# A change to a kernel

A Trainium2 kernel in raw Bass. Each change is traced through the code before it is run; then its result is given, and at the end why.

## The inputs

From the reference program:

~~~python
D_MODEL = 1024
BATCH = 1
SEQ = 1024
DEPTH = 1
N_MIXERS = 2
EPS = 1e-6
ATT_Q_HEADS = 16
ATT_KV_HEADS = 4
ATT_GROUP = ATT_Q_HEADS // ATT_KV_HEADS
ATT_HEAD_DIM = 64
WINDOW = 128
ATT_BLOCK = 128
REL_BUCKETS = 32
REL_MAX_DIST = 128
RET_HEADS = 4
RET_QK_DIM = D_MODEL // RET_HEADS
RET_V_DIM = 2 * RET_QK_DIM
RET_CHUNK = 128
ROPE_BASE = 10000.0
FFN_HIDDEN = -(-8 * D_MODEL // (3 * 256)) * 256
CHUNK = 64
N_MOD = 6
M_HEADS = 4
M_QK_DIM = 128
M_V_DIM = 256
M_QK_WIDTH = M_HEADS * M_QK_DIM
M_V_WIDTH = M_HEADS * M_V_DIM
CONV_WIDTH = 4
A_HEADS = 8
Q_LORA = 384
KV_LORA = 256
QK_NOPE = 128
QK_ROPE = 64
V_HEAD = 128
A_V_WIDTH = A_HEADS * V_HEAD
ROPE_THETA = 10000.0
Q_BLOCK = 128
N_BRANCHES = 2
IN_SIZES = (M_QK_WIDTH, M_QK_WIDTH, M_V_WIDTH, M_V_WIDTH, M_HEADS, M_HEADS,
            Q_LORA, KV_LORA, QK_ROPE, N_BRANCHES * D_MODEL)
D_IN = sum(IN_SIZES)
IN_SPLIT_POINTS = tuple(sum(IN_SIZES[:i + 1]) for i in range(len(IN_SIZES) - 1))
N_GROUPS = 4
def setup_inputs(seed=0):
    out = dict(first_inputs(seed))
    for name, value in second_inputs(seed + 1).items():
        if name != "x":
            out[name + "_2"] = value
    return out
def setup_inputs(seed=0):
    import zlib
    import numpy as np
    out = dict(_drawn_inputs(seed))
    spreads = {}
    factors = {'att_sink': 64.0,
     'mix_norm_pre': 3.931,
     'mix_norm_post': 2.864,
     'ffn_norm_pre': 2.675,
     'ffn_norm_post': 3.423,
     'mod_b_2': 3.458,
     'norm1_g_2': 8.0,
     'conv_b_2': 8.0,
     'igate_b_2': 64.0,
     'fgate_b_2': 7.545,
     'q_norm_g_2': 8.0,
     'kv_norm_g_2': 8.0,
     'w_uq_2': 3.751,
     'norm2_g_2': 5.39,
     'b_group_2': 7.762,
     'b_router_2': 8.0,
     'final_norm_g_2': 7.517}
    for name, (base, spread) in spreads.items():
        noise = np.random.default_rng([zlib.crc32(name.encode()), seed]).standard_normal(out[name].shape)
        drawn = base * np.exp(spread * noise) if base else spread * noise
        out[name] = __import__('jax').numpy.asarray(drawn.astype(out[name].dtype))
    for name, factor in factors.items():
        out[name] = (out[name] * factor).astype(out[name].dtype)
    return out
~~~

## The kernel

This version passes the check below. Parts that the changes do not touch are left out, as marked.

~~~python
from contextlib import ExitStack
import numpy as np
import concourse.bass as bass
from concourse import mybir
F32 = mybir.dt.float32
F32R = mybir.dt.float32r
I32 = mybir.dt.int32
U32 = mybir.dt.uint32
ACT = mybir.ActivationFunctionType
ALU = mybir.AluOpType
AX = mybir.AxisListType
P = 128
D = 1024
KD = D // P
# ... lines 15 to 19 left out
KF = FFN // P
KIB = 1024
BASE = 16512
X_AT = BASE
A_AT = X_AT + 32 * KIB
B_AT = A_AT + 64 * KIB
W_AT = B_AT + 64 * KIB
C_AT = W_AT + 24 * KIB
FREE_AT = C_AT + 4 * KIB
# ... lines 29 to 43 left out
    def place(self, name, shape, dt, at):
        return self.nc.alloc_sbuf_tensor_at(name, shape, dt, offset=at)
# ... lines 46 to 56 left out
        hi = self.place(name + "_w_hi", [P, 2, kw], F32R, at)
        lo = self.place(name + "_w_lo", [P, 2, kw], F32R, at + 8 * kw)
# ... lines 59 to 63 left out
class FirstWeights:
    def __init__(self, chip, name, w_dram, kw, hi, lo, raw=None):
        self.chip, self.w_dram, self.hi, self.lo = chip, w_dram, hi, lo
        self.raw = chip.place(name + "_first_raw", [P, kw], F32, FREE_AT + 5 * KIB)[:] if raw is None else raw
        self.arrived, self.hi_made = chip.sem(name + "_arrived"), chip.sem(name + "_first_hi")
    def end_sp(self, sp):
        sp.dma_start(self.raw, self.w_dram[0, :, :]).then_inc(self.arrived, 16)
# ... lines 71 to 73 left out
    def end_dve(self, dve):
# ... lines 75 to 79 left out
class NextProduct:
    EARLY = 6
    def __init__(self, chip, name, w_dram, w, halves, early=EARLY):
        self.early = early
        self.nc, self.w_dram, self.halves = chip.nc, w_dram, halves
        self.raw, self.hi, self.lo = (t[:, 0, :] for t in w)
        self.arrived, self.hi_made, self.lo_made = (chip.sem(f"{name}_next_{x}") for x in ("arrived", "hi_made", "lo_made"))
    def on_sp(self, sp):
        sp.dma_start(self.raw, self.w_dram[0, :, :]).then_inc(self.arrived, 16)
    def on_act(self, act):
# ... lines 90 to 96 left out
    def on_dve(self, dve):
        self.halves.subtract(dve, range(0, self.early))
class LaterModulation:
    TILES, SPLIT = 8, 5
    def __init__(self, chip, name, w_dram, cond_at, mod_at, places, cols=384, slots=1):
        self.chip, self.w_dram, self.cond_at, self.mod_at, self.COLS, self.slots = chip, w_dram, cond_at, mod_at, cols, slots
# ... lines 103 to 108 left out
        self.w_in = [chip.sem(f"{name}_w_in{u}") for u in range(slots)]
        self.summed, self.turned = (chip.sem(f"{name}_{x}") for x in ("summed", "turned"))
    def on_sp(self, sp, j, u):
        t = 2 * j + u
        sp.wait_ge(self.summed, KD * t + KD)
        if self.slots == 2:
            sp.dma_start(self.w[u][:].rearrange("p k n -> p (k n)"),
                         self.w_dram[ds(t), :, :].rearrange("s p n -> p (s n)")).then_inc(self.w_in[u], 16)
            return
        cut = self.SPLIT * self.COLS
        for w, part in zip(self.w, (slice(0, cut), slice(cut, KD * self.COLS))):
            sp.dma_start(w[:].rearrange("p k n -> p (k n)"),
                         self.w_dram[ds(t), :, part].rearrange("s p n -> p (s n)")).then_inc(self.w_in[0], 16)
    def start_sp(self, sp):
        sp.sem_inc(self.summed, KD * self.slots)
    def start_pe(self, pe):
        pe.sem_inc(self.turned, 2)
    def on_dve(self, dve, j, u):
        t = 2 * j + u
        made = KD * t + KD * self.slots
        acc = self.acc[u][:]
        if self.slots == 2:
            dve.wait_ge(self.w_in[u], 16 * j + 16)
        else:
            dve.wait_ge(self.w_in[0], 32 * t + 32)
        dve.wait_ge(self.turned, t + 1)
        for k in range(KD):
            if self.slots == 2:
                w = self.w[u][:, k, :]
            else:
                w = self.w[0][:, k, :] if k < self.SPLIT else self.w[1][:, k - self.SPLIT, :]
            c = self.chip.act_c[:, self.cond_at + k:self.cond_at + k + 1]
            if k == 0:
                dve.tensor_scalar(acc, w, c, None, ALU.mult).then_inc(self.summed, 1)
            else:
                dve.wait_ge(self.summed, made + k)
                dve.scalar_tensor_tensor(acc, w, c, acc, ALU.mult, ALU.add).then_inc(self.summed, 1)
    def turn(self, pe, t, slot):
        pe.wait_ge(self.summed, KD * t + KD + KD * self.slots)
# ... lines 148 to 152 left out
    def on_pe(self, pe, j, u):
# ... lines 154 to 160 left out
    def end_pe(self, pe):
        self.turn(pe, self.TILES - 1, 1)
    def end_dve(self, dve):
# ... lines 164 to 167 left out
def rstd_steps(chip, name, width, n, bank, summed, out):
# ... lines 169 to 171 left out
    def on_dve(dve):
        dve.wait_ge(root, 1)
        nc.vector.reciprocal(out[:], out[:]).then_inc(done, 1)
        dve.wait_ge(done, 1)
    def on_act(act):
# ... lines 177 to 179 left out
def norm_modulate(chip, name, xs, n_k, n, load_x=None, update=None, gain=None, scale_col=None, shift_col=None,
# ... lines 181 to 187 left out
    coef = chip.place(name + "_coef", [P, KD], F32, FREE_AT + 13 * KIB + 128)
# ... lines 189 to 205 left out
        engine.tensor_tensor(lo[:, k, :], full(k), hi[:, k, :].bitcast(F32), ALU.subtract).then_inc(q["lo"], 1)
# ... lines 207 to 210 left out
    with nc.Block() as block:
        @block.sync
        def _(sp):
            if beside:
                beside[0](sp)
            if load_x is not None:
                for u in range(4):
                    sp.dma_start(xs[:, 2 * u:2 * u + 2, :], load_x[:, 2 * u:2 * u + 2, :]).then_inc(x_in[u], 16)
# ... lines 219 to 276 left out
                    nc.vector.tensor_copy(coef[:, 0:n_k], gain).then_inc(q["coef"], 1)
# ... lines 278 to 280 left out
                    nc.vector.tensor_tensor(coef[:], chip.mod[:, y_gate[0]:y_gate[0] + KD], y_gate[1], ALU.mult).then_inc(q["coef"], 1)
# ... lines 282 to 321 left out
def gemm(chip, name, w_dram, n_m, n_k, hi, lo, n, banks_read, on_act=None, on_dve=None, on_pool=None,
         on_sp=None, on_pe=None, start=None, end=None, chunks=1, raw_at=None, halves=None, unroll=False, w=None, ahead=None,
         following=None, first_sp=None, second_sp=None):
    nc = chip.nc
    start, end = start or {}, end or {}
# ... lines 327 to 341 left out
    def pairs(engine, body, unroll=False):
# ... lines 343 to 352 left out
    with nc.Block() as block:
        @block.sync
        def _(sp):
# ... lines 356 to 361 left out
            def load(s, slot):
                sp.wait_ge(hi_made, s + 1)
                sp.wait_ge(lo_made, s + 1)
                sp.dma_start(w_raw[:, slot, :], w_dram[ds(s), :, :].rearrange("m p n -> p (m n)")).then_inc(w_in[slot], 16)
# ... lines 366 to 522 left out
def project(chip, name, w_dram, n_k, hi, lo, n, y, acc, post_gain, gate_col, chunks=1, raw_at=None, load_x=None, beside=None, halves=None,
            spill=None, other=None, w=None, unroll=False, first_sp=None, second_sp=None, following=None):
    nc = chip.nc
    sq = [chip.place(f"{name}_sq{u}", [P, n], F32, FREE_AT + (5 + 4 * u) * KIB) for u in range(2)]
    coef = chip.place(name + "_coef", [P, KD], F32, FREE_AT + 13 * KIB + 256)
    squared, added, copied, coef_made = (chip.sem(f"{name}_{x}") for x in ("squared", "added", "copied", "coef_made"))
    x_in = chip.sem(name + "_x_in")
    def start_sp(sp):
        sp.sem_inc(copied, 2)
        if beside:
            beside.start_sp(sp)
# ... lines 534 to 536 left out
    def end_dve(dve):
        dve.wait_ge(squared, KD + 1)
# ... lines 539 to 542 left out
    def end_pe(pe):
# ... lines 544 to 551 left out
    def on_pe(pe, j, u):
# ... lines 553 to 556 left out
    def end_sp(sp):
        if load_x is not None:
            sp.dma_start(chip.x[:], load_x).then_inc(x_in, 16)
            sp.wait_ge(x_in, 16)
    def start_act(act):
        if gate_col is not None:
            act.wait_ge(coef_made, 1)
    def on_act(act, j, u, sums, used, done):
        if following and 2 * j + u == KD - 1:
            act.wait_ge(used, done - 1)
            following.on_act(act)
        act.wait_ge(used, done)
        act.wait_ge(added, 2 * j + u + 1)
        nc.scalar.activation(sq[u][:], sums, ACT.Square).then_inc(squared, 1)
        if gate_col is None:
            nc.scalar.copy(tile_of(y, 2 * j + u), sums).then_inc(copied, 1)
        elif spill is None:
            nc.scalar.activation(tile_of(y, 2 * j + u), sums, ACT.Identity, scale=coef[:, ds(2 * j + u)]).then_inc(copied, 1)
        else:
            if j >= 1:
                act.wait_ge(y_sent[u], 16 * j)
            nc.scalar.activation(y_ring[u][:], sums, ACT.Identity, scale=coef[:, ds(2 * j + u)]).then_inc(copied, 1)
            act.wait_ge(copied, 2 * j + u + 3)
            act.dma_start(spill[2 * j + u, :, :], y_ring[u][:]).then_inc(y_sent[u], 16)
        if other:
            other.on_act(act, 2 * j + u)
# ... lines 583 to 590 stand in the diff
        if following and 2 * j + u == KD - 1:
            following.on_dve(dve)
        dve.wait_ge(squared, 2 * j + u + 1)
        dve.wait_ge(added, 2 * j + u + 1)
        nc.vector.tensor_tensor(acc[:], acc[:], sq[1 - u][:], ALU.add).then_inc(added, 1)
        if other:
            other.on_dve(dve, 2 * j + u)
    gemm(chip, name, w_dram, KD, n_k, hi, lo, n, lambda pe, j, u: pe.wait_ge(copied, 2 * j + u + 1),
         on_act=on_act, on_dve=on_dve, on_sp=beside and beside.on_sp, on_pe=on_pe,
         start={"act": start_act, "dve": start_dve, "sp": start_sp, "pe": start_pe},
         end={"sp": end_sp, "dve": end_dve, "pe": end_pe, "act": end_act},
         chunks=chunks, raw_at=raw_at, halves=halves, unroll=unroll or other is not None, w=w, following=following, second_sp=second_sp, first_sp=first_sp)
class Sevenths:
    EARLY = 7
    G_AT = A_AT + 32 * KIB
    FIRST_ORDER = ("gate_a", "gate_b")
    ORDER = ("sum2", "sum1", "sum3", "sum4", "up_b")
    def __init__(self, chip, w_dram, w_out_dram, w_out, y, y_acc, x_dram, g_dram, m2_dram, s0_dram):
        self.chip, self.nc, self.w_dram, self.y, self.y_acc, self.x_dram = chip, chip.nc, w_dram, y, y_acc, x_dram
        self.g_dram, self.m2_dram, self.s0_dram = g_dram, m2_dram, s0_dram
        place = chip.place
# ... lines 612 to 636 left out
        self.coef = place("fi_coef", [P, 2, KD], F32, FREE_AT + 18 * KIB)
        self.sq = two("sq", B_AT + 60 * KIB)
        self.sq_sum = place("fi_sq_sum", [P, HALF], F32, B_AT + 58 * KIB)
        self.w_out = w_out
# ... lines 641 to 671 left out
    def on_sp(self, sp, early):
        q = self.q
        def load_first(j):
            sp.dma_start(self.first_raw[j % 2][:].rearrange("p a n -> p (a n)"), self.w_dram[2 * j, :, :]).then_inc(self.first_in[j % 2], 16)
        def load(j):
            sp.dma_start(self.raw[j % 2][:].rearrange("p m a n -> p m (a n)"),
                         self.w_dram[2 * j:2 * j + 2, :, :].rearrange("m p n -> p m n")).then_inc(self.raw_in[j % 2], 16)
# ... lines 679 to 709 left out
        for j in range(KF - 1):
# ... lines 711 to 719 left out
            if j == 4:
                early.load(sp, lambda: sp.wait_ge(q["out_lo"], 1), (0,))
        return store
    def on_pe(self, pe):
        q, chip, mm_ = self.q, self.chip, self.nc.tensor.matmul
# ... lines 725 to 743 left out
        for half in range(2):
            mm_(chip.psum[:, 1 + half, :], chip.ones[:], self.y_acc[:, half * HALF:(half + 1) * HALF], start=True, stop=True)\
                .then_inc(q["y_summed"], 1)
        for k in range(KD):
            pe.wait_ge(q["squared"], k + 1)
            mm_(chip.psum[:, 3, :], chip.ones[:], self.sq[k % 2][:], start=(k == 0), stop=(k == KD - 1)).then_inc(q["used"], 1)
# ... lines 750 to 782 left out
    def on_act(self, act, early):
        q, nc, chip = self.q, self.nc, self.chip
# ... lines 785 to 845 left out
        for half in range(2):
            act.wait_ge(q["y_summed"], half + 1)
# ... lines 848 to 851 left out
        for k in range(KD):
# ... lines 853 to 855 left out
            act.activation(self.sq[k % 2][:], self.x(k, 0), ACT.Square).then_inc(q["squared"], 1)
# ... lines 857 to 862 left out
        for n in range(2 * KF + 1):
# ... lines 864 to 873 left out
            if 2 <= n <= 9:
                k = n - 2
                act.wait_ge(q["x_new"], KD + k + 1)
                if k == 0:
                    act.activation(self.sq_sum[:], self.x(0, 1), ACT.Square).then_inc(q["squared"], 1)
                else:
                    if k >= 3:
                        act.wait_ge(q["added"], k - 2)
                    act.activation(self.sq[k % 2][:], self.x(k, 1), ACT.Square).then_inc(q["squared"], 1)
# ... lines 883 to 891 left out
        for j in range(KF):
# ... lines 893 to 905 left out
            if j == 2:
                act.wait_ge(q["out_in"], 16)
                nc.scalar.copy(self.w_out[1][:, 0, :], self.out_raw[:]).then_inc(q["out_hi"], 1)
    def on_dve(self, dve, early):
        q, v, chip = self.q, self.nc.vector, self.chip
# ... lines 911 to 924 left out
        def update(k, half):
            n = 2 * KD * half + k
            if k >= 2:
                dve.wait_ge(q["x_new"], KD * half + k - 1)
# ... lines 929 to 931 left out
            v.tensor_tensor(self.x(k, half), self.x(k, half), self.t[k % 2][:], ALU.add).then_inc(q["x_new"], 1)
        def scaled(k, half):
            if k >= 2:
                dve.wait_ge(q["full_made"], KD * half + k - 1)
            v.tensor_tensor(self.t[k % 2][:], self.x(k, half), self.rstd[:], ALU.mult).then_inc(q["t_made"], 1)
# ... lines 937 to 1003 left out
        for n in range(2 * KF):
# ... lines 1005 to 1012 left out
            elif n <= 10:
                if n <= 8:
                    update(n - 1, 1)
                if n >= 4:
                    k = n - 3
                    dve.wait_ge(q["squared"], KD + k + 1)
                    if k >= 2:
                        dve.wait_ge(q["added"], k - 1)
                    v.tensor_tensor(self.sq_sum[:], self.sq_sum[:], self.sq[k % 2][:], ALU.add).then_inc(q["added"], 1)
# ... lines 1022 to 1091 left out
    def run(self, early):
        q = self.q
        with self.nc.Block() as block:
            @block.sync
            def _(sp):
# ... lines 1097 to 1101 left out
                early.load(sp, lambda: sp.wait_ge(early.lo_made, self.EARLY), (4,))
# ... lines 1103 to 1112 left out
class LoadTiles:
    def __init__(self, tiles, free, until):
        self.tiles, self.free, self.until = tiles, free, until
    def on_act(self, act, m):
        if 1 <= m <= len(self.tiles.tiles):
            self.tiles.load(act, lambda: act.wait_ge(self.free, self.until), (m - 1,))
    def on_dve(self, dve, m):
        pass
    def on_pe(self, pe, m):
        pass
class UpdateAndNorm:
    def __init__(self, chip, acc, y_dram, gain, scale_col, shift_col, x_dram):
        self.chip, self.acc, self.y_dram, self.gain, self.scale_col, self.shift_col, self.x_dram = \
            chip, acc, y_dram, gain, scale_col, shift_col, x_dram
        self.rstd = chip.place("un_rstd", [P, HALF], F32, FREE_AT + 2 * KIB)
        self.coef = chip.place("un_coef", [P, KD], F32, FREE_AT + 4 * KIB)
# ... lines 1129 to 1131 left out
        self.y_summed, self.y_root, self.y_inverted, self.y_scaled, self.x_new, self.squared, self.added, self.summed, self.root, \
            self.inverted, self.t_made, self.x_sent, self.x_in = \
            (chip.sem("un_" + s) for s in ("y_summed", "y_root", "y_inverted", "y_scaled", "x_new", "squared", "added", "summed", "root",
# ... lines 1135 to 1138 left out
    def load_x(self, sp):
        sp.dma_start(self.chip.x[:], self.x_dram).then_inc(self.x_in, 16)
    def load_y(self, act, k):
        if k >= 2:
            act.wait_ge(self.y_scaled, k - 1)
        act.dma_start(self.ring[k % 2][:], self.y_dram[k, :, :]).then_inc(self.y_in[k % 2], 16)
    def on_act(self, act, m):
# ... lines 1146 to 1156 left out
        elif m <= 4:
# ... lines 1158 to 1160 left out
            for n in (2 * m - 6, 2 * m - 5):
                if n >= 1:
                    act.wait_ge(self.added, 2 * n - 1)
                for u in range(2):
                    act.activation(self.ring[u][:], self.x(2 * n + u), ACT.Square).then_inc(self.squared, 1)
# ... lines 1166 to 1168 left out
    def on_dve(self, dve, m):
# ... lines 1170 to 1184 left out
        elif m <= 4:
            for n in (2 * m - 6, 2 * m - 5):
                dve.wait_ge(self.squared, 2 * n + 2)
# ... lines 1188 to 1206 left out
    def on_pe(self, pe, m):
# ... lines 1208 to 1214 left out
class LastNorm:
# ... lines 1216 to 1220 left out
        self.chip, self.y, self.y_acc, self.gain, self.scale_col, self.shift_col = chip, y, y_acc, gain, scale_col, shift_col
        self.hi, self.lo, self.x_dram = hi, lo, x_dram
# ... lines 1223 to 1226 left out
        self.sq = [chip.place(f"ln_sq{u}", [P, HALF], F32, B_AT + (56 + 2 * u) * KIB) for u in range(4)]
        self.coef = chip.place("ln_coef", [P, KD], F32, FREE_AT + 12 * KIB)
# ... lines 1229 to 1232 left out
    def x(self, k, half=1):
# ... lines 1234 to 1236 left out
    def first_pair(self, pe, w_hi, w_lo, hi, lo, w_lo_made, used):
        chip, mm_ = self.chip, self.chip.nc.tensor.matmul
# ... lines 1239 to 1254 left out
        for k in range(KD):
            pe.wait_ge(self.squared, k + 1)
            mm_(chip.psum[:, 5, :], chip.ones[:], self.sq[k % 4][:], start=(k == 0), stop=(k == KD - 1)).then_inc(self.used, 1)
# ... lines 1258 to 1262 left out
    def on_act(self, act, split):
        chip = self.chip
# ... lines 1265 to 1274 left out
        for k in range(KD):
# ... lines 1276 to 1278 left out
            act.activation(self.sq[k % 4][:], self.x(k), ACT.Square).then_inc(self.squared, 1)
# ... lines 1280 to 1292 left out
    def on_dve(self, dve, split_first):
        chip, v = self.chip, self.chip.nc.vector
# ... lines 1295 to 1330 left out
def ffn(chip, w_in_dram, w_out_dram, mod_w_dram, att_y, att_acc, y_dram, x_dram, g_dram, m2_dram, s0_dram):
    w_out = chip.weights_in_turns("ffo", KF // 2 * P, A_AT + 16 * KIB)
    g = [chip.place(f"ff{h}_g", [P, KF, 2, HALF], F32R, A_AT + 32 * KIB) for h in range(2)]
    acc = [chip.place(f"ff{h}_yacc", [P, HALF], F32, FREE_AT + (14 + 2 * h) * KIB) for h in range(2)]
    y = chip.place("ff1_y", [P, KD, HALF], F32, A_AT)
    gate_up = Sevenths(chip, w_in_dram, w_out_dram, w_out, att_y, att_acc, x_dram, g_dram, m2_dram, s0_dram)
    first = TileHalves(chip, "ff0g", g_dram[0], gate_up.g_sent[0],
                       ((range(0, 3), A_AT + 56 * KIB), (range(3, 7), A_AT), (range(7, 11), A_AT + 8 * KIB), (range(11, 15), X_AT + 16 * KIB),
                        (range(15, 19), A_AT), (range(19, 21), X_AT + 24 * KIB), (range(21, 22), X_AT + 28 * KIB)),
                       g[0][:, :, 0, :], g[0][:, :, 1, :], first=Sevenths.EARLY, between=11)
    gate_up.run(first)
# ... lines 1342 to 1359 stand in the diff
BAND = 3 * P
BIG = -8.0e30
def token_major(chip, pe, a_hi, a_lo, w_hi, w_lo, n_k, width, before, summed, bank=0):
    nc = chip.nc
    for n in range(NB):
        before(n)
        for k in range(n_k):
            for p3, (a, w) in enumerate(((a_hi, w_hi), (a_hi, w_lo), (a_lo, w_hi))):
                mm = nc.tensor.matmul(chip.psum[:, bank + n % 2, 0:width], a[:, k, n * P:(n + 1) * P],
                                      w[:, k * width:(k + 1) * width], start=(k == 0 and p3 == 0),
                                      stop=(k == n_k - 1 and p3 == 2))
        mm.then_inc(summed, 1)
class BandWeights:
    KW = KD * P
    TILES = 3 * 4
    def __init__(self, chip, w_dram):
        self.nc, self.w_dram = chip.nc, w_dram
        self.raw = chip.place("ba_raw", [P, 2, self.KW], F32, B_AT + 24 * KIB)
        self.hi = [chip.place(f"ba_w_hi{u}", [P, self.KW], F32R, W_AT + 8 * u * KIB) for u in range(2)]
        self.lo = [chip.place(f"ba_w_lo{u}", [P, self.KW], F32R, W_AT + (16 + 4 * u) * KIB) for u in range(2)]
        self.w_in = [chip.sem(f"ba_w_in{u}") for u in range(2)]
        self.hi_made, self.lo_made = chip.sem("ba_hi_made"), chip.sem("ba_lo_made")
    def load(self, sp, s):
        if s >= 2:
            sp.wait_ge(self.lo_made, s - 1)
        sp.dma_start(self.raw[:, s % 2, :], self.w_dram[s, :, :]).then_inc(self.w_in[s % 2], 16)
# ... lines 1386 to 1392 left out
def opening(chip, A, h_hi, h_lo, v, bias, bias_table_dram, weights):
# ... lines 1394 to 1407 left out
    coef = chip.place("op_coef", [P, KD], F32, FREE_AT + 16 * KIB + 128)
# ... lines 1409 to 1421 left out
    def half(a, n):
# ... lines 1423 to 1425 left out
    with nc.Block() as block:
        @block.sync
        def _(sp):
            sp.dma_start(cond[:], A["conds"]).then_inc(q["cond_in"], 16)
# ... lines 1430 to 1432 left out
            sp.dma_start(v_raw[:], A["band_wv"]).then_inc(q["wv_in"], 16)
# ... lines 1434 to 1438 left out
            sp.dma_start(chip.mod_bias[:], A["mod_b"]).then_inc(q["small_in"], 16)
            sp.dma_start(chip.gains[:], A["gains"].rearrange("p (g k) -> p g k", k=KD)).then_inc(q["small_in"], 16)
            sp.dma_start(rel[:], A["rel"]).then_inc(q["tables_in"], 16)
            sp.dma_start(onehot[:], A["onehot"]).then_inc(q["tables_in"], 16)
            sp.dma_start(mask[:], A["outside"]).then_inc(q["tables_in"], 16)
# ... lines 1444 to 1595 left out
            v_.scalar_tensor_tensor(coef[:], chip.mod[:, SC:SC + KD], 1.0, chip.gains[:, 0, :], ALU.add, ALU.mult).then_inc(q["coef"], 1)
# ... lines 1597 to 1637 left out
        lo, hi = max(0, n - 1), min(NB, n + 2)
# ... lines 1639 to 1809 left out
class Halves:
    splits = False
    def __init__(self, chip, name, y, hi, lo, n_k, slot=0, first=0, between=None):
        self.between = between
        self.nc, self.y, self.hi, self.lo, self.n_k, self.slot, self.first = chip.nc, y, hi, lo, n_k, slot, first
# ... lines 1815 to 1823 left out
    def on_act(self, act, second=None):
# ... lines 1825 to 1830 left out
    def on_dve(self, dve):
        self.subtract(dve, range(self.first, self.n_k))
    def on_pe(self, pe, slot, k, part):
        if slot == self.slot and part < 2:
            pe.wait_ge((self.hi_made, self.lo_made)[part], k + 1)
class LateHalves(Halves):
# ... lines 1837 to 1839 left out
    def on_act(self, act, second=None):
# ... lines 1841 to 1844 left out
    def on_dve(self, dve):
        for step in self.steps:
            step(dve, XH - 1, 1)
        super().on_dve(dve)
class TileHalves(Halves):
    def __init__(self, chip, name, g_dram, sent, groups, hi, lo, first, between):
        super().__init__(chip, name, None, hi, lo, KF, first=first, between=between)
# ... lines 1852 to 1859 left out
    def load(self, engine, wait, groups):
        wait()
        for n in groups:
            tiles = self.tiles[n]
            for k in tiles[-2:]:
                engine.wait_ge(self.sent[k % 2], 16 * (k // 2) + 16)
            engine.dma_start(self.whole[n][:], self.g_dram[tiles[0]:tiles[-1] + 1, :, :].rearrange("k p t -> p k t")).then_inc(self.arrived[n], 16)
# ... lines 1867 to 1878 left out
def latents(chip, A, h_hi, h_lo, lat, ckv_hi, ckv_lo, key_hi, key_lo, table, sums, weights, halves, kept):
# ... lines 1880 to 1882 left out
    sq = {0: chip.place("lat_sq0", [P, S], F32, B_AT + 8 * KIB), 1: chip.place("lat_sq1", [P, S], F32, B_AT + 12 * KIB),
# ... lines 1884 to 1890 left out
    def start_act(act):
        act.sem_inc(q["copied"], 2)
        act.dma_start(table[:], A["rope"]).then_inc(q["loaded"], 16)
        act.dma_start(fold[:], A["fold"]).then_inc(q["loaded"], 16)
# ... lines 1895 to 1898 left out
    def on_act(act, j, u, sums, used, done):
        m = 2 * j + u
        act.wait_ge(used, done)
        if m in sq:
            nc.scalar.activation(sq[m][:], sums, ACT.Square).then_inc(q["squared"], 1)
# ... lines 1904 to 1914 left out
    def on_dve(dve, j, u, sums, used, done):
        v, m = nc.vector, 2 * j + u
        if m == 1:
            dve.wait_ge(q["squared"], 2)
            v.tensor_tensor(sq[0][:], sq[0][:], sq[1][:], ALU.add).then_inc(q["paired"], 1)
        elif m == KEY:
            dve.wait_ge(q["loaded"], 32)
            dve.wait_ge(q["copied"], KEY + 3)
            v.tensor_tensor(turned[:], lat[:, at[KEY], :], table[:], ALU.mult).then_inc(q["made"], 1)
        elif m == GATES:
            weights.split_v_lo(dve)
        elif m == CQ:
            dve.wait_ge(q["root"], 1)
            v.reciprocal(rstd[:], rstd[:]).then_inc(q["rstd"], 1)
            dve.wait_ge(q["rstd"], 1)
            for k in range(KV_K):
                v.tensor_tensor(lat[:, at[k], :], lat[:, at[k], :], rstd[:], ALU.mult).then_inc(q["t"], 1)
            for k in range(KV_K):
                dve.wait_ge(q["t"], k + 1)
                v.tensor_scalar(lat[:, at[k], :], lat[:, at[k], :], chip.gains[:, 6, Q_K + k:Q_K + k + 1], None, ALU.mult)\
                    .then_inc(q["full"], 1)
        elif m == CQ + 1:
            dve.wait_ge(q["folded"], 1)
            key = chip.psum[:, 6:8, :].rearrange("p h t -> p (h t)")
            v.memset(key_lo[0:64, :].bitcast(F32), 0.0)
            v.tensor_copy(key_hi[:], key).then_inc(q["key_made"], 1)
            dve.wait_ge(q["key_made"], 1)
            v.tensor_tensor(key_lo[64:P, :], key[64:P, :], key_hi[64:P, :].bitcast(F32), ALU.subtract)
            dve.wait_ge(q["squared"], 4)
            v.tensor_tensor(sq[CQ][:], sq[CQ][:], sq[CQ + 1][:], ALU.add)
            for k in range(KV_K):
                dve.wait_ge(q["hi"], k + 1)
                v.tensor_tensor(ckv_lo[:, k, :], lat[:, at[k], :], ckv_hi[:, k, :].bitcast(F32), ALU.subtract)
    def on_pe(pe, j, u):
# ... lines 1949 to 1959 left out
    gemm(chip, "lat", A["w_lat"], N_LAT, KD, h_hi, h_lo, S, lambda pe, j, u: pe.wait_ge(q["copied"], 2 * j + u + 1),
         on_act=on_act, on_dve=on_dve, on_pe=on_pe, start={"act": start_act},
         raw_at=raw_at, halves=halves, unroll=True)
class KeptRemainder:
# ... lines 1964 to 1967 left out
    def load(self, sp, first, end):
        sp.dma_start(self.tile[:, first:end, :].bitcast(F32), self.dram[:, first:end, :]).then_inc(self.back, 16)
class LatentWeights:
    WQ, WK, WN = 0, Q_K * P, (Q_K + KV_K) * P
    def __init__(self, chip, w_dram, wv_dram):
        self.nc, self.w_dram, self.wv_dram = chip.nc, w_dram, wv_dram
        self.raw = chip.place("la_raw", [P, self.WN], F32, W_AT + 12 * KIB)
        self.hi = chip.place("la_w_hi", [P, self.WN], F32R, W_AT + 4 * KIB)
        self.lo = chip.place("la_w_lo", [P, self.WN], F32R, W_AT + 8 * KIB)
# ... lines 1977 to 1993 left out
    def load(self, sp, h):
        sp.dma_start(self.raw[:], self.w_dram[ds(h), :, :].rearrange("h p n -> p (h n)")).then_inc(self.w_in, 16)
class TurnedQueries:
# ... lines 1997 to 1999 left out
        self.chip, self.w_dram, self.table_dram, self.kept = chip, w_dram, table_dram, kept
        width = 4 * Q_K * P
        self.raw = chip.place("tq_raw", [P, width], F32, A_AT + 14 * KIB)
        self.hi = chip.place("tq_w_hi", [P, width], F32R, A_AT + 20 * KIB)
        self.lo = chip.place("tq_w_lo", [P, width], F32R, A_AT + 26 * KIB)
# ... lines 2005 to 2017 left out
    def start_sp(self, sp):
        sp.wait_ge(self.kept.sent, 16)
        sp.dma_start(self.raw[:], self.w_dram).then_inc(self.w_in, 16)
# ... lines 2021 to 2029 left out
    def load(self, sp, h, out, arrived):
        for part in range(self.PARTS):
            sp.dma_start(out[part * 32:(part + 1) * 32, :].bitcast(F32), self.dram[part, ds(32 * h, 32), :]).then_inc(arrived, 16)
# ... lines 2033 to 2369 left out
class GateRows:
    ONE, LI, F, T, B, G, M = range(7)
    def __init__(self, chip, gates, bias_dram, rows_dram, g_cols, first):
        self.chip, self.gates, self.bias_dram, self.rows_dram, self.g_cols = chip, gates, bias_dram, rows_dram, g_cols
        self.first = first
# ... lines 2375 to 2379 left out
    def start_sp(self, sp):
        sp.dma_start(self.bias[:], self.bias_dram).then_inc(self.loaded, 16)
    def start_dve(self, dve):
        dve.memset(self.r[:, self.ONE, :], 1.0).then_inc(self.step, 1)
    def on_act(self, act, j, u):
# ... lines 2385 to 2407 left out
    def on_dve(self, dve, j, u):
        v, r, step = self.chip.nc.vector, self.r, self.step
        ONE, LI, F, T, B, G, M = self.ONE, self.LI, self.F, self.T, self.B, self.G, self.M
        if (j, u) == (2, 1):
            dve.wait_ge(step, 5)
            v.tensor_scalar(r[:, T, :], r[:, T, :], 1.0, None, ALU.add).then_inc(step, 1)
        elif (j, u) == (4, 1):
            dve.wait_ge(step, 7)
            v.tensor_scalar(r[:, F, :], r[:, F, :], 0.0, None, ALU.min).then_inc(step, 1)
            dve.wait_ge(step, 8)
            v.tensor_tensor(r[:, F, :], r[:, F, :], r[:, G, :], ALU.subtract).then_inc(step, 1)
            dve.wait_ge(step, 9)
            v.tensor_tensor_scan(r[:, B, :], r[:, ONE, :], r[:, F, :], 0.0, ALU.mult, ALU.add).then_inc(step, 1)
        elif (j, u) == (5, 1):
            dve.wait_ge(step, 10)
            v.tensor_tensor(r[:, G, :], r[:, LI, :], r[:, B, :], ALU.subtract).then_inc(step, 1)
            dve.wait_ge(step, 11)
            v.tensor_tensor_scan(r[:, M, :], r[:, ONE, :], r[:, G, :], 0.0, ALU.mult, ALU.max).then_inc(step, 1)
            dve.wait_ge(step, 12)
            v.tensor_tensor(r[:, T, :], r[:, B, :], r[:, M, :], ALU.add).then_inc(step, 1)
        elif (j, u) == (7, 0):
            self.first.on_dve(dve)
# ... lines 2430 to 2432 left out
    def end_pe(self, pe):
# ... lines 2434 to 2436 left out
    def end_dve(self, dve):
        dve.wait_ge(self.g_turned, 1)
        self.chip.nc.vector.tensor_copy(self.g_cols[:].rearrange("p h n -> p (h n)"), self.chip.psum[:, 7, 0:XH * NB])
class FirstHeadWeights:
    def __init__(self, chip, w_dram):
        self.nc, self.w_dram = chip.nc, w_dram
        self.raw = chip.place("ml_raw", [P, 2, KD * P], F32, X_AT + 4 * KIB)
        self.hi = chip.place("ml_hi", [P, 2, KD * P], F32R, X_AT + 12 * KIB)
        self.lo = chip.place("ml_lo", [P, 2, KD * P], F32R, X_AT + 20 * KIB)
        self.arrived = [chip.sem(f"ml_first_in{m}") for m in range(2)]
        self.hi_made = chip.sem("ml_first_hi")
    def on_sp(self, sp):
        for m in range(2):
            sp.dma_start(self.raw[:, m, :], self.w_dram[m, :, :]).then_inc(self.arrived[m], 16)
    def on_act(self, act):
# ... lines 2452 to 2454 left out
    def on_dve(self, dve):
        for m in range(2):
            dve.wait_ge(self.hi_made, m + 1)
            self.nc.vector.tensor_tensor(self.lo[:, m, :], self.raw[:, m, :], self.hi[:, m, :].bitcast(F32), ALU.subtract)
def mlstm(chip, first, part_stored, w_dram, wv_dram, conv_dram, rows_dram, g_cols, h_hi, h_lo, y, sums_dram, ahead):
# ... lines 2460 to 2478 left out
    later = chip.place("ml_later", [P, P], F32, FREE_AT + 17 * KIB)
# ... lines 2480 to 2492 left out
    def span(c, j):
        first = max(c * HALF, j * P)
# ... lines 2495 to 2531 left out
    with nc.Block() as block:
# ... lines 2533 to 2564 left out
        def _(pool):
            nc.gpsimd.memset(zero[:], 0.0).then_inc(s_["zero_made"], 1)
            nc.gpsimd.memset(later[:], 0.0).then_inc(s_["later_made"], 1)
# ... lines 2568 to 2734 left out
def merge(chip, name, w_dram, h, branch, out, part_dram, last, halves, beside=None, w=None, following=None):
# ... lines 2736 to 2740 left out
    def on_act(act, j, u, sums, used, done):
# ... lines 2742 to 2756 left out
    def on_dve(dve, j, u, sums, used, done):
        if u == 0 and following and isinstance(j, int) and j == KD - 1:
            following.on_dve(dve)
        if u == 1:
            dve.wait_ge(used, done)
            dve.wait_ge(th_made, j + 2)
            if last:
                dve.wait_ge(added, j + 1)
            else:
                dve.wait_ge(stored, 16 * j + 16)
            nc.vector.scalar_tensor_tensor(mix[:, 0, :], th[:], 1.0, sums, ALU.add, ALU.mult).then_inc(mixed, 1)
            if last:
                dve.wait_ge(mixed, j + 2)
                dve.wait_ge(part_in, 16 * j + 16)
                nc.vector.tensor_tensor(tile_of(out, j), mix[:, 0, :], part[:], ALU.add).then_inc(added, 1)
        if beside:
            beside.on_dve(dve, j, u)
    def end_dve(dve):
        if beside:
            beside.end_dve(dve)
    def end_pe(pe):
        if beside:
            beside.end_pe(nc.tensor)
# ... lines 2780 to 2782 left out
    def start_sp(sp):
        sp.sem_inc(mixed, 1)
        sp.sem_inc(th_made, 1)
        if last:
            sp.sem_inc(added, 1)
        if beside:
            beside.start_sp(sp)
        if not last:
            sp.sem_inc(stored, 16)
    def end_sp(sp):
        if beside:
            beside.end_sp(sp)
    gemm(chip, name, w_dram, 2 * KD, KD, (h[0], branch[0]), (h[1], branch[1]), S,
         lambda pe, j, u: pe.wait_ge((th_made, mixed)[u], j + 1), on_act=on_act, on_dve=on_dve,
# ... lines 2797 to 2805 stand in the diff
    x_in = [chip.sem(f"go_x_in{u}") for u in range(2)]
    def start_sp(sp):
# ... lines 2808 to 2818 stand in the diff
        act.wait_ge(added, 2 * j + u + 3)
        act.wait_ge(summed, 2 * j + u + 1)
        nc.scalar.activation(sq[u][:], tile_of(chip.x, 2 * j + u), ACT.Square).then_inc(squared, 1)
    def start_dve(dve):
        nc.vector.memset(acc[:], 0.0).then_inc(halved, 1)
        nc.vector.memset(sq[1][:], 0.0).then_inc(squared, 1)
# ... lines 2825 to 2830 stand in the diff
                                       ALU.mult, ALU.add).then_inc(added, 1)
        dve.wait_ge(squared, 2 * j + u + 1)
# ... lines 2833 to 2839 stand in the diff
N_MORE = (TOPK * S - NE) // P
N_BLK = NE + N_MORE
N_OUT = G + NE
FAR = 1000.0
def norm_route(chip, gain, scale_col, shift_col, wr_dram, br_dram, h, h_tm_dram, x_tm, slot_w, more_rows, token_ids,
               xg, raw, squares, gate_col, gate_r, weights, in_blk, of_blk, go_on):
    nc = chip.nc
    x = chip.x
    tt = [chip.place(f"n3_t{u}", [P, HALF], F32, B_AT + (56 + 2 * u) * KIB) for u in range(4)]
    rstd = chip.place("n3_rstd", [P, S], F32, W_AT + 12 * KIB)
    wr = chip.place("ro_wr", [P, KD, N_OUT], F32, W_AT)
    br = chip.place("ro_br", [N_OUT, 1], F32, W_AT + 2 * KIB)
    coef = chip.place("n3_coef", [P, KD], F32, W_AT + 2 * KIB + 64)
# ... lines 2853 to 2890 left out
    def half(a, n):
        return a[:, n * HALF:(n + 1) * HALF]
    with nc.Block() as block:
# ... lines 2894 to 2989 left out
        def _(act):
# ... lines 2991 to 3016 left out
            for n in range(2):
                act.wait_ge(q["product"], n + 1)
                nc.scalar.activation(half(lgt, n), chip.psum[0:N_OUT, 2 + n, :], ACT.Identity, bias=br[:, 0:1]).then_inc(q["lgt"], 1)
# ... lines 3020 to 3026 left out
        def _(dve):
# ... lines 3028 to 3033 left out
            v.scalar_tensor_tensor(coef[:], chip.mod[:, scale_col:scale_col + KD], 1.0, gain, ALU.add, ALU.mult).then_inc(q["coef"], 1)
# ... lines 3035 to 3037 left out
            for n in range(2):
                dve.wait_ge(q["root"], n + 1)
                v.reciprocal(half(rstd, n), half(rstd, n)).then_inc(q["rstd"], 1)
                dve.wait_ge(q["rstd"], n + 1)
                for k in range(KD):
                    if KD * n + k >= 4:
                        dve.wait_ge(q["whole"], KD * n + k - 3)
                    v.tensor_tensor(tt[k % 4][:], half(x[:, k, :], n), half(rstd, n), ALU.mult).then_inc(q["t"], 1)
# ... lines 3046 to 3078 left out
            v.tensor_tensor(o32[:, 3, :, :], csum[:].rearrange("p e t -> p t e"), m, ALU.subtract).then_inc(q["before"], 1)
# ... lines 3080 to 3178 left out
def experts_programs(chip, raw, xg, h_tm_dram, sums_dram, more_rows, token_ids, slot_w, weights, in_blk, of_blk, combine):
# ... lines 3180 to 3215 left out
    def on_sp(sp, route):
        sp.wait_ge(route["ids"], 2)
        combine.start_sp(sp)
        for i in range(3, N_BLK + 1):
            if i < N_BLK and order[i] < NE:
                g_free(sp, i)
                raw.load_g(sp, i, order[i])
            if i >= 4 and order[i - 1] < NE:
                d_free(sp, i - 1)
                raw.load_d(sp, i - 1, order[i - 1])
        combine.on_sp(sp)
# ... lines 3227 to 3258 left out
    def on_pe(pe, route):
# ... lines 3260 to 3317 left out
    def on_act(act):
# ... lines 3319 to 3373 left out
    def on_dve(dve, t_stored):
# ... lines 3375 to 3428 left out
class Combine:
# ... lines 3430 to 3434 left out
        self.chip, self.x_tm, self.gate_r, self.sums_dram, self.final_dram, self.out_dram = \
# ... lines 3436 to 3446 left out
        self.sq = chip.place("co_sq", [P, D], F32, W_AT)
# ... lines 3448 to 3463 left out
    def start_sp(self, sp):
        sp.dma_start(self.fin_r[:], self.final_dram.broadcast_to([P, D])).then_inc(self.fin_in, 16)
    def on_sp(self, sp):
        sp.wait_ge(self.ready, 1)
        for i in (4, 0, 1, 5, 2, 6, 3, 7):
            sp.dma_start(self.tile(i), self.sums_dram[i * P:(i + 1) * P, :]).then_inc(self.e_in[i], 16)
        for n, i in enumerate(self.ORDER):
            sp.wait_ge(self.made, n + 1)
            sp.dma_start(self.out_dram[i * P:(i + 1) * P, :], self.y[:, i, :]).then_inc(self.out_done, 16)
        sp.wait_ge(self.out_done, 16 * NB)
# ... lines 3474 to 3497 left out
    def on_pe(self, pe):
# ... lines 3499 to 3524 left out
    def on_act(self, act):
# ... lines 3526 to 3528 left out
        for n, i in enumerate(self.ORDER):
# ... lines 3530 to 3532 left out
            nc.scalar.activation(self.sq[:], self.pair(i), ACT.Square, accum_out=st[:, 0, i:i + 1]).then_inc(self.summed, 1)
# ... lines 3534 to 3542 left out
    def on_dve(self, dve, psum_o):
        v, st = self.chip.nc.vector, self.st
        def scale(i):
            dve.wait_ge(self.e_in[i], 16)
            v.tensor_tensor(self.tile(i), self.tile(i), self.gate_r[:], ALU.mult)\
                .then_inc(self.to_add if i in self.ADDED else self.scaled, 1)
        def finish(i):
            n = self.ORDER.index(i)
            dve.wait_ge(self.root, n + 1)
            v.reciprocal(st[:, 3, i:i + 1], st[:, 2, i:i + 1]).then_inc(self.var, 1)
            dve.wait_ge(self.var, n + 1)
            v.scalar_tensor_tensor(self.y[:, i, :], self.pair(i), st[:, 3, i:i + 1], self.fin_r[:],
                                   ALU.mult, ALU.mult).then_inc(self.made, 1)
        v.tensor_tensor(self.o[:], psum_o, self.gate_r[:], ALU.mult).then_inc(self.o_made, 1)
        dve.wait_ge(self.o_hi_made, 1)
        v.tensor_tensor(self.o_lo[:], self.o[:], self.o_hi[:].bitcast(F32), ALU.subtract).then_inc(self.o_lo_made, 1)
        scale(4)
        scale(0)
        scale(1)
        scale(5)
        scale(2)
        dve.wait_ge(self.fin_in, 16)
        finish(0)
        finish(1)
        scale(6)
        finish(2)
        scale(3)
        scale(7)
        finish(4)
        finish(5)
        finish(3)
        finish(6)
        finish(7)
def two_blocks(nc, A):
    with ExitStack() as ctx:
        chip = Chip(nc, ctx)
        low = 32 * KIB
        bias_rows = nc.dram_tensor("bias_rows", [AH, HALF], F32).ap()
        x_mid = nc.dram_tensor("x_mid", [P, KD, S], F32).ap()
        part = nc.dram_tensor("merged_part", [KD, P, S], F32).ap()
        decay_rows = nc.dram_tensor("decay_rows", [3, XH, S], F32).ap()
        h_tm = nc.dram_tensor("h_token_major", [S, D], F32).ap()
        sums = nc.dram_tensor("expert_sums", [S, D], F32).ap()
# ... lines 3586 to 3618 left out
        last = LastNorm(chip, *ff_last, chip.gains[:, 4, :], 56, 48, h[0], h[1], x_mid)
        kept = KeptRemainder(chip, h[1])
        queries = TurnedQueries(chip, A["w_lar"], A["rope_heads"], kept)
        latents(chip, A, h[0], h[1], lat, ckv[0], ckv[1], key[0], key[1], table, cq_sums, la_w, last, kept)
# ... lines 3623 to 3625 left out
        latent_attention(chip, la_w, queries, lat[:, 4:N_LAT, :], cq_sums, cq, ckv, key, branch,
                         FirstWeights(chip, "ga", A["w_merge_a"], KD * P, ga_w[1], ga_w[2], raw=ga_raw[:]))
# ... lines 3628 to 3630 left out
        ml_first = FirstHeadWeights(chip, A["w_ml"])
        part_stored = merge(chip, "ga", A["w_merge_a"], h, branch_s, None, part, last=False,
                            halves=Halves(chip, "la_s", branch, branch_s[0], branch_s[1], KD, slot=1, between=4), w=ga_w,
                            beside=GateRows(chip, lat[:, 0, :], A["gate_bias"], decay_rows, g_cols, ml_first))
        gm_w = chip.weights("gm", KD * P)
        ahead = FirstWeights(chip, "gm", A["w_merge_m"], KD * P, gm_w[1], gm_w[2], raw=gm_w[0][:, 0, :])
        steps, y_made = mlstm(chip, ml_first, part_stored, A["w_ml"], A["w_mlv"], A["conv"], decay_rows, g_cols, h[0], h[1], branch, sums, ahead)
        merged = chip.place("merged", [P, KD, S], F32, X_AT)
        merged_s = pair("merged_s", A_AT)
        go_w = chip.weights("go", KD * P)
        me_s = Halves(chip, "me_s", merged, merged_s[0], merged_s[1], KD, first=NextProduct.EARLY)
# ... lines 3642 to 3648 stand in the diff
        more_rows = chip.place("more_rows", [P, N_MORE], I32, C_AT + 2304)
        slot_w = chip.place("slot_weights", [P, N_BLK], F32, C_AT + 2304 + 64)
        token_ids = chip.place("token_ids", [P, N_BLK], I32, C_AT + 2304 + 256)
        weights = chip.place("route_weights", [P, TOPK, NB], F32, C_AT + 2304 + 448)
        in_blk = chip.place("in_blk", [P, TOPK * NB, P], F32, FREE_AT)
        of_blk = chip.place("of_blk", [P, TOPK * NB, N_BLK], F32, W_AT + 8 * KIB)
        gate_r = chip.place("gate_row", [P, D], F32, A_AT + 60 * KIB)
        raw = ExpertWeights(chip, A["w_experts_gu"], A["w_experts_d"])
        xg = [chip.place(f"ex_xg{u}", [P, D], F32, at)
              for u, at in enumerate((W_AT + 16 * KIB, W_AT + 20 * KIB, A_AT + 56 * KIB))]
        norm_route(chip, chip.gains[:, 5, :], 80, 72, A["w_route"], A["b_route"], whole, h_tm, x_tm, slot_w, more_rows,
                   token_ids, xg, raw, squares, 88, gate_r, weights, in_blk, of_blk,
                   experts_programs(chip, raw, xg, h_tm, sums, more_rows, token_ids, slot_w, weights, in_blk, of_blk,
                                    Combine(chip, x_tm, gate_r, token_ids, sums, A["final_gain"], A["out"])))
# ... lines 3663 to 3731 left out
        "w_out": feature_tiles(I["w_out_2"][0]),
# ... lines 3733 to 3751 left out
~~~

## The check

Each version is built for the chip and then run in the instruction-level simulator with its race detector on. The run must end, and the outputs must be finite and agree with the reference within bounds. A version can fail by a data race, a semaphore race, a deadlock, NaN or inf, wrong values, a read of memory that it has not written, or a refusal by the build. The simulator fills memory that was never written with NaN and refuses most reads of bytes that still belong to an earlier tile.

## Change 1, to the kernel above

~~~diff
--- before.py
+++ after.py
@@ -583,8 +583,9 @@
     def start_dve(dve):
         if gate_col is not None:
             nc.vector.tensor_tensor(coef[:], chip.mod[:, gate_col:gate_col + KD], post_gain, ALU.mult).then_inc(coef_made, 1)
+        nc.vector.memset(sq[1][:], 0.0).then_inc(squared, 1)
+        dve.wait_ge(squared, 1)
         nc.vector.memset(acc[:], 0.0).then_inc(added, 1)
-        nc.vector.memset(sq[1][:], 0.0).then_inc(squared, 1)
     def on_dve(dve, j, u, sums, used, done):
         if beside:
             beside.on_dve(nc.vector, j, u)
@@ -1342,18 +1343,16 @@
     second = TileHalves(chip, "ff1g", g_dram[1], gate_up.g_sent[1],
                         ((range(0, 6), X_AT), (range(6, 11), X_AT + 12 * KIB), (range(11, 16), X_AT + 22 * KIB), (range(16, 22), A_AT)),
                         g[1][:, :, 0, :], g[1][:, :, 1, :], first=SECOND_EARLY, between=SECOND_EARLY + 3)
-    def later(half):
-        return LaterModulation(chip, f"ff{half}m", mod_w_dram[8 * half:8 * half + 8, :, :], KD, (6 + 3 * half) * KD,
-                               (B_AT + 56 * KIB, A_AT + 27 * KIB))
+    later = LaterModulation(chip, "ff0m", mod_w_dram[0:8, :, :], KD, 6 * KD, (B_AT + 56 * KIB, A_AT + 27 * KIB))
     project(chip, "ff0o", w_out_dram, KF, g[0][:, :, 0, :], g[0][:, :, 1, :], HALF, None, acc[0], chip.gains[:, 3, :], 40, chunks=2,
-            beside=later(0), spill=y_dram, halves=first, w=w_out, unroll=True, first_sp=lambda sp: first.load(sp, lambda: None, (6,)),
+            beside=later, spill=y_dram, halves=first, w=w_out, unroll=True, first_sp=lambda sp: first.load(sp, lambda: None, (6,)),
             other=LoadTiles(second, first.lo_made, KF), following=NextProduct(chip, "ff1o", w_out_dram, w_out, second, SECOND_EARLY))
     update = UpdateAndNorm(chip, acc[0], y_dram, chip.gains[:, 4, :], 56, 48, x_dram)
     def load_x(sp):
         sp.wait_ge(second.lo_made, KF)
         update.load_x(sp)
     project(chip, "ff1o", w_out_dram, KF, g[1][:, :, 0, :], g[1][:, :, 1, :], HALF, y, acc[1], chip.gains[:, 3, :], 40, chunks=2,
-            beside=later(1), other=update, halves=second, w=w_out, unroll=True, second_sp=load_x)
+            other=update, halves=second, w=w_out, unroll=True, second_sp=load_x)
     return y, acc[1]
 AH, AG, DH = 16, 4, 64
 HPG = AH // AG
@@ -2797,9 +2796,9 @@
          start={"dve": start_dve, "sp": start_sp}, end={"sp": end_sp, "dve": end_dve, "pe": end_pe},
          halves=halves, unroll=beside is not None, w=w, following=following)
     return stored
-def gated_output(chip, w_dram, hi, lo, gate_col, load_x, halves, w):
+def gated_output(chip, w_dram, hi, lo, gate_col, load_x, halves, w, beside):
     nc = chip.nc
-    coef = chip.place("go_coef", [P, KD], F32, FREE_AT)
+    coef = chip.place("go_coef", [P, KD], F32, FREE_AT + 3 * KIB + 512)
     acc = chip.place("go_acc", [P, S], F32, FREE_AT + 4 * KIB)
     sq = [chip.place(f"go_sq{u}", [P, S], F32, FREE_AT + (8 + 4 * u) * KIB) for u in range(2)]
     halved, added, squared, summed = (chip.sem("go_" + x) for x in ("halved", "added", "squared", "summed"))
@@ -2808,11 +2807,13 @@
         sp.sem_inc(added, 2)
         for u in range(2):
             sp.sem_inc(x_in[u], 16)
+        beside.start_sp(sp)
     def on_sp(sp, j, u):
         m = 2 * j + u
         sp.wait_ge(halves.lo_made, m + 1)
         sp.wait_ge(x_in[u], 16 * j + 16)
         sp.dma_start(tile_of(chip.x, m), load_x[:, ds(m), :].rearrange("p m t -> p (m t)")).then_inc(x_in[u], 16)
+        beside.on_sp(sp, j, u)
     def start_act(act):
         act.sem_inc(summed, 1)
     def on_act(act, j, u, sums, used, done):
@@ -2825,6 +2826,7 @@
         nc.vector.tensor_scalar(coef[:], chip.mod[:, gate_col:gate_col + KD], 0.5, None, ALU.mult).then_inc(halved, 1)
         dve.wait_ge(halved, 2)
     def on_dve(dve, j, u, sums, used, done):
+        beside.on_dve(nc.vector, j, u)
         dve.wait_ge(used, done)
         dve.wait_ge(x_in[u], 16 * j + 32)
         nc.vector.scalar_tensor_tensor(tile_of(chip.x, 2 * j + u), sums, coef[:, ds(2 * j + u)], tile_of(chip.x, 2 * j + u),
@@ -2833,7 +2835,8 @@
         dve.wait_ge(summed, 2 * j + u + 1)
         nc.vector.tensor_tensor(acc[:], acc[:], sq[1 - u][:], ALU.add).then_inc(summed, 1)
     gemm(chip, "go", w_dram, KD, KD, hi, lo, S, lambda pe, j, u: pe.wait_ge(added, 2 * j + u + 1),
-         on_act=on_act, on_dve=on_dve, on_sp=on_sp, start={"act": start_act, "dve": start_dve, "sp": start_sp}, halves=halves, w=w)
+         on_act=on_act, on_dve=on_dve, on_sp=on_sp, start={"act": start_act, "dve": start_dve, "sp": start_sp, "pe": beside.start_pe},
+         end={"dve": beside.end_dve, "pe": beside.end_pe}, on_pe=beside.on_pe, halves=halves, w=w)
     return acc, sq[1]
 G, EPG, TOPK, DE = 4, 8, 2, 256
 NE = G * EPG
@@ -3642,7 +3645,8 @@
         merge(chip, "gm", A["w_merge_m"], h, branch_s, merged, part, last=True,
               halves=LateHalves(chip, "ml_s", branch, branch_s[0], branch_s[1], KD, steps, y_made, slot=1), w=gm_w,
               following=NextProduct(chip, "go", A["w_out"], go_w, me_s))
-        squares = gated_output(chip, A["w_out"], merged_s[0], merged_s[1], 64, x_mid, halves=me_s, w=go_w)
+        squares = gated_output(chip, A["w_out"], merged_s[0], merged_s[1], 64, x_mid, halves=me_s, w=go_w,
+                               beside=LaterModulation(chip, "gom", A["mod_w2"][8:16, :, :], KD, 9 * KD, (B_AT, B_AT + 12 * KIB), slots=2))
         chip.renew_semaphores()
         whole = chip.place("h3", [P, KD, S], F32, B_AT)
         x_tm = chip.place("x_tm", [P, NB, D], F32, A_AT)
~~~

### Trace

1. Hunks in order.
 - `project.start_dve`: the memset of `sq[1]` (inc `squared`) moves ahead of the memset of `acc` (inc `added`), with `dve.wait_ge(squared, 1)` between them.
 - `ffn`: `later(half)` becomes one `LaterModulation` "ff0m" for tiles 0:8 and `mod_at` 48. The product "ff1o" loses `beside`, so columns 72..95 of `chip.mod` are no longer made there.
 - `gated_output`: new argument `beside`; `coef` moves from `FREE_AT` to `FREE_AT + 3*KIB + 512`.
 - Its SP start and `on_sp`, its DVE body, and the PE start, body and end call `beside`; `end_dve` also does.
 - `two_blocks`: passes `LaterModulation("gom", A["mod_w2"][8:16], KD, 9*KD, (B_AT, B_AT+12K), slots=2)`.

2. Reordered start of `project`. ACT's first increment of `squared` comes after `act.wait_ge(added, 1)`, and `added` first rises at the memset of `acc`, now behind `wait_ge(squared, 1)`. Can anything but the memset meet that wait? No: ACT is held until `added` is 1. No cycle forms, since the DVE waits only for its own memset.

3. Why the order matters for "ff1o". Trip m=0 has `dve.wait_ge(squared, 1)` and then reads `sq[1]`. In the former order ACT's Square could have supplied that 1. Now the memset supplies count 1 before `added` reaches 1. Trip m=1 waits `squared` 2 (memset and Square 0) and reads `sq[0]`. Trip m=2: ACT waits `added` 3, meaning the memset and the adds of tiles 0 and 1; the add of tile 1 read `sq[0]`, so overwriting it is ordered. Last trip m=7: ACT waits `added` 8, DVE waits `squared` 8. Counts agree.

4. Removal of `beside` in "ff1o". `start_sp` tests `if beside`; `on_dve` tests `if beside`; `on_sp=beside and beside.on_sp` gives None, and gemm's default for `on_sp` is None. The bodies of `start_pe`, `on_pe` and `end_dve` are left out in part. The waits that leave are on `summed`, `turned` and `w_in` of the removed object, which guard its own buffers. The x load in `load_x` is guarded by `second.lo_made`, and `second_sp=load_x` stays.

5. Who reads columns 72..95 before they are made? `gated_output` reads from column 64 for eight columns: 64..71. `LastNorm` and `UpdateAndNorm` read 56 and 48, eight columns each. All are in 48..71, which "ff0m" makes with 8 x 384 / 128 = 24 columns. Columns 72, 80 and 88 are passed to `norm_route` only, after `gated_output`. DRAM slice 8:16 is what `8*half:8*half+8` gave for half 1, and 9*KD equals (6+3)*KD. The name behind ffn's `mod_w_dram` is in a left-out line.

6. Weight slots. One tile is 8*384*4 = 12288 bytes, so slot 0 is B_AT..+12K and slot 1 +12K..+24K, without overlap. Is B in use during "go"? `merged` is at X_AT, `merged_s` is placed at A_AT and `go_w` comes from the W weights helper. The coefficient, accumulator and squares are in FREE. No printed operand of "go" is in B, and `h3` is placed there only later. The placements of `h` and `branch_s` are left out, but their reads belong to merge's Block, which ends before this one. Merge's last `mixed` add also waited on `used`, so the matmuls of its last tile had completed.

7. SP counts for slots=2. `start_sp` adds 8*2 = 16 to `summed`. Tile 0 waits 8 and tile 1 waits 16: both pass at once. Tile 2 waits 24 = 16 + 8, all eight reads of tile 0's slot. Tile 5 waits 48 = 16 + 32, tiles 0..3 done. Tile 7 waits 64 = 16 + 48, tiles 0..5 done. Each refill follows the last read of its slot.

8. DVE counts. Tile t waits `w_in[u]` at 16j+16: t=0 slot 0 at 16, t=5 (j=2) slot 1 at 48, t=7 slot 1 at 64. Could a later DMA fill an earlier count? Each slot has its own semaphore, and its next load is issued only after DVE read the former one, so two never share a semaphore in flight. This matches the Trainium skill's DMA page, which asks for one semaphore per in-flight slot. Within a tile `made` is 8t+16, and k waits `made+k`; t=0, k=1 waits 17, its own first product. SP's 16 preceded the load that DVE waited for, so no other increment can meet 17.

9. PE counts. `start_pe` adds 2 to `turned`. DVE tile 0 waits 1, tile 1 waits 2, tile 2 waits 3, which is the turn of tile 0; `acc[0]` is then free. Turn t waits 8t+24: t=0 waits 24, all of tile 0; t=7 waits 80 = 16 + 64. `end_pe` makes the last turn. Its bank, and the handling of the first trip in `on_pe`, are left out.

10. Is there a cycle? SP at trip t needs DVE's tile t-2, `halves.lo_made` and x_in. DVE at trip t needs SP's load of t and the turn of t-2. From `beside`, the turn of tile t-2 needs only DVE's tile t-2. SP's wait is looser than with slots=1, where the start is 8 and tile 1 waits for all of tile 0. `halves.lo_made` is incremented by the subtractions, which do not need `beside`. The exact place of the callbacks within gemm is left out, but each dependency above points to an earlier trip.

11. Does `unroll` matter? "go" is not unrolled, so j may be a loop value. The printed code uses `ds(t)`, multiplication and addition on j; `self.slots == 2`, `range(KD)` and u are Python values. `on_sp` indexes `self.w[u]` statically. No printed branch compares j.

12. FREE space. `coef` is 32 bytes at +3584..+3616, clear of `acc` at +4096. Two `beside` accumulators of 384 fp32 would be 3072 bytes; their placement is left out, so the moved `coef` fits such a layout but does not prove it. `sq` at +8K and +12K is unchanged.

13. Operands and sources. `tensor_scalar` and `scalar_tensor_tensor` take fp32 from SBUF with a [P,1] scalar from `act_c`, start partition 0 throughout, so the hang for inputs in different quadrants in the skill's VectorE page does not arise. `act_c` must still hold the condition here; its placement is left out, and no printed write touches it after `opening`. `gated_output` already orders its x loads on `x_in[u]`; `beside.on_sp` follows the x load, so the wait on `summed` delays only later issues.

14. Weighing. The reordered memsets close by `act.wait_ge(added, ...)`. The riskiest new access is the refill of B_AT slots beside DVE's reads; `sp.wait_ge(self.summed, KD * t + KD)` with the start of 16 closes it. What remains lies in unprinted lines: the turn's bank and scratch placement, and the lifetimes of `act_c` and the bias. Nothing printed leads to a failure, so a pass is forecast.

Verdict before the run: it passes the check (chance of passing: 80 in 100).

### Result

The version passed the check. It also gave the right result on a Trainium2 chip.

## Why change 1 passed

A near version failed with a semaphore race:

~~~text
SemaphoreRace: Activation (I-11382) increments semaphore 201:ff1o_squared from 1 to 2 and is not ordered after DVE (I-11591)'s wait for it >= 1, which can be met by DVE (I-11589) (incremented it to 1) and also by this update: on hardware the wait may pass after either.
~~~

From that version to this one:

~~~diff
--- before.py
+++ after.py
@@ -584,6 +584,7 @@
         if gate_col is not None:
             nc.vector.tensor_tensor(coef[:], chip.mod[:, gate_col:gate_col + KD], post_gain, ALU.mult).then_inc(coef_made, 1)
+        nc.vector.memset(sq[1][:], 0.0).then_inc(squared, 1)
+        dve.wait_ge(squared, 1)
         nc.vector.memset(acc[:], 0.0).then_inc(added, 1)
-        nc.vector.memset(sq[1][:], 0.0).then_inc(squared, 1)
     def on_dve(dve, j, u, sums, used, done):
         if beside:
~~~

The easiest place to break is the wait for `squared` in `project`'s first DVE trip, in "ff1o". The near version has the `acc` memset (inc `added`) first and then the `sq[1]` memset (inc `squared`), with no wait between them. ACT's `act.wait_ge(added, 2 * j + u + 1)` then opens at 1 without knowing whether the `sq[1]` memset has counted. ACT's Square may add to `squared` before DVE's `dve.wait_ge(squared, 2 * j + u + 1)` has passed. The message names this: Activation I-11382 is not ordered after DVE I-11591's wait for >= 1, which I-11589 (likely the `sq[1]` memset) can meet too.

In this version `dve.wait_ge(squared, 1)` stands before the `acc` memset, whose `added` increment is what ACT needs. Every ACT increment therefore follows that wait, and the wait in trip 0 is already met by the memset.

In the kernel before the change the old order passed. Its protection in "ff1o" was likely `beside.on_dve(nc.vector, j, u)`, which ran ahead of the `squared` wait. It waits for its own later DVE products on `summed`, so the memset was complete before the wait. The change removes that call from "ff1o". The deciding rule is that, unless the engine already knew the increments that meet a wait to have landed, for example from its earlier waits, an increment which the wait did not count and which can also meet it must be ordered after the wait or after the increments that it counted; the message reports a case with neither.

The trace in hindsight. The forecast was right. Steps 2 and 3 decided it: they find that "ACT's Square could have supplied that 1" in the old order, and that the new wait closes it. They omit what protected the old order in the passing kernel, likely the `beside` call that step 4 sees leave. One clause is false: step 10 ends with "each dependency above points to an earlier trip", but the same step has DVE at trip t need SP's load of t, which is the same trip. There is still no cycle in what the step lists, since SP's load of t needs only DVE's tile t-2 from `beside`. Recounted: tile 7's refill waits 64 = 16 + 48, the last turn waits 80 = 16 + 64, tile 2 waits `turned` 3, and `coef` ends at 3616. Steps 4, 5, 6, 9, 10, 12 and 13 rested partly on left-out lines; the pass settles their doubts about bank, scratch placement, `act_c` and gemm's callback order for this version. Step 14 ranks the slot refill riskiest, while the near run shows the memset order to be the tender point.

To carry over. When a change takes optional side work out of a shared loop, check whether its waits were what proved that a start-up increment had landed. Where two engines increment one semaphore and an early wait counts only the first engine's increment, order the second engine's increment after that wait or after the counted increment, for example by a wait for the first increment before the signal that releases the second engine.
